# MoE routing index load split over the two pair-row semaphores, with unused parameters and helpers removed

A Trainium2 kernel in raw Bass, reviewed for correctness before it was run.

## The reference

~~~python
import math
import jax, jax.numpy as jnp
from jax import lax
import numpy as np
D_MODEL = 1024
BATCH = 1
SEQ = 512
DEPTH = 1
DEC_BATCH = 8
DEC_SEQ = 16
PAST_LEN = 512
CHUNK = 64
QBLOCK = 128
DA_HEADS = 4
DA_DV = D_MODEL // 2 // DA_HEADS
DA_DH = DA_DV // 2
DA_QK = DA_HEADS * 2 * DA_DH
DA_WIDTH = DA_HEADS * DA_DV
GDN_HEADS = 4
GDN_DV = D_MODEL // 2 // GDN_HEADS
GDN_DK = GDN_DV
GDN_WIDTH = GDN_HEADS * GDN_DV
GDN_QKV = GDN_HEADS * (2 * GDN_DK + GDN_DV)
CONV_W = 4
IN_COLS = 2 * DA_QK + DA_WIDTH + GDN_QKV + 2 * GDN_HEADS + GDN_WIDTH
MIX_WIDTH = DA_WIDTH + GDN_WIDTH
X_HEADS = 4
X_DH = D_MODEL // X_HEADS
N_MEM = 256
N_GROUPS = 4
E_PER_GROUP = 8
N_EXPERTS = N_GROUPS * E_PER_GROUP
TOP_K = 2
D_EXPERT = 256
NORM_EPS = 1e-6
NEG_INF = -1e30
kernel_name = 'hybrid_diffattn_gdn_hmoe_stream_step'
def rmsnorm(x, g):
    xf = x.astype(jnp.float32)
    y = xf * lax.rsqrt(jnp.mean(xf * xf, axis=-1, keepdims=True) + NORM_EPS)
    return (y * g.astype(jnp.float32)).astype(x.dtype)
def l2norm(x):
    xf = x.astype(jnp.float32)
    return xf * lax.rsqrt(jnp.sum(xf * xf, axis=-1, keepdims=True) + NORM_EPS)
def diff_attn_core(q, k, v, q_pos, k_pos, lam):
    s = jnp.einsum('bqhmd,bkhmd->bhmqk', q, k).astype(jnp.float32) * (DA_DH ** -0.5)
    visible = (q_pos[:, None] // CHUNK) >= (k_pos[None, :] // CHUNK)
    p = jax.nn.softmax(jnp.where(visible, s, NEG_INF), axis=-1)
    a = p[:, :, 0] - lam * p[:, :, 1]
    return jnp.einsum('bhqk,bkhe->bqhe', a.astype(v.dtype), v)
def diff_attn_prompt(q, k, v, lam):
    B, T = q.shape[0], q.shape[1]
    nb = T // QBLOCK
    qb = jnp.moveaxis(q.reshape((B, nb, QBLOCK) + q.shape[2:]), 1, 0)
    k_pos = jnp.arange(T)
    def one_block(args):
        q_blk, start = args
        return diff_attn_core(q_blk, k, v, start + jnp.arange(QBLOCK), k_pos, lam)
    o = lax.map(one_block, (qb, jnp.arange(nb) * QBLOCK))
    return jnp.moveaxis(o, 0, 1).reshape((B, T) + o.shape[3:])
def causal_short_conv(x, prev, conv_w):
    T = x.shape[1]
    xp = jnp.concatenate([prev.astype(x.dtype), x], axis=1)
    y = sum(xp[:, j:j + T] * conv_w[j] for j in range(CONV_W))
    return jax.nn.silu(y), xp[:, xp.shape[1] - (CONV_W - 1):]
def gated_delta_rule(q, k, v, g, beta, s0):
    f32 = jnp.float32
    B, T, H, DK = k.shape
    DV = v.shape[-1]
    n = -(-T // CHUNK)
    pad = n * CHUNK - T
    def to_blocks(a):
        a = a.astype(f32)
        a = jnp.pad(a, [(0, 0), (0, pad)] + [(0, 0)] * (a.ndim - 2))
        a = a.reshape((B, n, CHUNK) + a.shape[2:])
        return jnp.moveaxis(a, (1, 2), (0, 3))
    qc = to_blocks(q) * (DK ** -0.5)
    kc, vc, bc = to_blocks(k), to_blocks(v), to_blocks(beta)
    gc = jnp.cumsum(to_blocks(g), axis=-1)
    idx = jnp.arange(CHUNK)
    causal = idx[:, None] >= idx[None, :]
    strict = idx[:, None] > idx[None, :]
    decay = jnp.exp(jnp.where(causal, gc[..., :, None] - gc[..., None, :], NEG_INF))
    kb = kc * bc[..., None]
    lower = jnp.where(strict, jnp.einsum('nbhid,nbhjd->nbhij', kb, kc) * decay, 0.0)
    eye = jnp.eye(CHUNK, dtype=f32)
    t_inv = lax.linalg.triangular_solve(eye + lower, jnp.broadcast_to(eye, lower.shape),
                                        left_side=True, lower=True, unit_diagonal=True)
    u = jnp.einsum('nbhij,nbhjd->nbhid', t_inv, vc * bc[..., None])
    w = jnp.einsum('nbhij,nbhjd->nbhid', t_inv, kb * jnp.exp(gc)[..., None])
    a_intra = jnp.einsum('nbhid,nbhjd->nbhij', qc, kc) * decay
    q_dec = qc * jnp.exp(gc)[..., None]
    k_tail = kc * jnp.exp(gc[..., -1:] - gc)[..., None]
    g_last = jnp.exp(gc[..., -1])
    def block_step(s, xs):
        u_i, w_i, a_i, q_i, kt_i, gl_i = xs
        v_new = u_i - jnp.einsum('bhck,bhkv->bhcv', w_i, s)
        o_i = jnp.einsum('bhck,bhkv->bhcv', q_i, s) + jnp.einsum('bhij,bhjv->bhiv', a_i, v_new)
        s = s * gl_i[..., None, None] + jnp.einsum('bhck,bhcv->bhkv', kt_i, v_new)
        return s, o_i
    s_fin, o = lax.scan(block_step, s0.astype(f32), (u, w, a_intra, q_dec, k_tail, g_last))
    o = jnp.moveaxis(o, (0, 3), (1, 2)).reshape(B, n * CHUNK, H, DV)[:, :T]
    return o, s_fin
def memory_kv(mem, g_mem, w_ck, w_cv):
    B, M = mem.shape[0], mem.shape[1]
    m = rmsnorm(mem, g_mem)
    return ((m @ w_ck).reshape(B, M, X_HEADS, X_DH), (m @ w_cv).reshape(B, M, X_HEADS, X_DH))
def cross_attn(h, mem_k, mem_v, w_cq, w_co):
    B, T, _ = h.shape
    q = (h @ w_cq).reshape(B, T, X_HEADS, X_DH)
    s = jnp.einsum('bqhd,bmhd->bhqm', q, mem_k).astype(jnp.float32) * (X_DH ** -0.5)
    p = jax.nn.softmax(s, axis=-1).astype(h.dtype)
    o = jnp.einsum('bhqm,bmhd->bqhd', p, mem_v)
    return o.reshape(B, T, X_HEADS * X_DH) @ w_co
def hier_moe(x, w_grp, b_grp, w_rt, b_rt, w_gate, w_up, w_down):
    N = x.shape[0]
    grp_prob = jax.nn.softmax((x @ w_grp).astype(jnp.float32) + b_grp.astype(jnp.float32), axis=-1)
    g_top, g_idx = lax.top_k(grp_prob, 1)
    e_logits = ((x @ w_rt).astype(jnp.float32) + b_rt.astype(jnp.float32)).reshape(N, N_GROUPS, E_PER_GROUP)
    in_grp = jnp.take_along_axis(e_logits, g_idx[:, :, None], axis=1)[:, 0]
    e_top, e_idx = lax.top_k(in_grp, TOP_K)
    e_w = jax.nn.softmax(e_top, axis=-1) * g_top
    flat = g_idx * E_PER_GROUP + e_idx
    comb = jnp.sum(jax.nn.one_hot(flat, N_EXPERTS, dtype=jnp.float32) * e_w[..., None], axis=1).astype(x.dtype)
    out = jnp.zeros_like(x)
    for gi in range(N_GROUPS):
        sl = slice(gi * E_PER_GROUP, (gi + 1) * E_PER_GROUP)
        hg = jax.nn.silu(jnp.einsum('nd,edf->nef', x, w_gate[sl])) * jnp.einsum('nd,edf->nef', x, w_up[sl])
        out = out + jnp.einsum('nef,efd->nd', hg * comb[:, sl, None], w_down[sl])
    return out
def trunk_layer(x, mem_k, mem_v, past_k, past_v, conv_prev, s_prev, lam_init,
                g_mix, w_in, lam_q1, lam_k1, lam_q2, lam_k2, g_subln, conv_w, a_log, dt_bias,
                g_gdn_out, w_out, g_cross, w_cq, w_co, g_ffn, w_grp, b_grp, w_rt, b_rt,
                w_gate, w_up, w_down):
    f32 = jnp.float32
    B, T, _ = x.shape
    h = rmsnorm(x, g_mix)
    sizes = (DA_QK, DA_QK, DA_WIDTH, GDN_QKV, GDN_HEADS, GDN_HEADS, GDN_WIDTH)
    cuts = [int(c) for c in np.cumsum(sizes)[:-1]]
    dq, dk, dv, gqkv, ga, gb, gz = jnp.split(h @ w_in, cuts, axis=-1)
    dq = dq.reshape(B, T, DA_HEADS, 2, DA_DH)
    dk = dk.reshape(B, T, DA_HEADS, 2 * DA_DH)
    dv = dv.reshape(B, T, DA_HEADS, DA_DV)
    lam = (jnp.exp(jnp.sum(lam_q1.astype(f32) * lam_k1.astype(f32)))
           - jnp.exp(jnp.sum(lam_q2.astype(f32) * lam_k2.astype(f32))) + lam_init)
    if past_k is None:
        o_da = diff_attn_prompt(dq, dk.reshape(B, T, DA_HEADS, 2, DA_DH), dv, lam)
    else:
        P = past_k.shape[1]
        k_all = jnp.concatenate([past_k.astype(dk.dtype), dk], axis=1).reshape(B, P + T, DA_HEADS, 2, DA_DH)
        v_all = jnp.concatenate([past_v.astype(dv.dtype), dv], axis=1)
        o_da = diff_attn_core(dq, k_all, v_all, P + jnp.arange(T), jnp.arange(P + T), lam)
    o_da = rmsnorm(o_da, g_subln) * (1.0 - lam_init)
    if conv_prev is None:
        conv_prev = jnp.zeros((B, CONV_W - 1, GDN_QKV), x.dtype)
    if s_prev is None:
        s_prev = jnp.zeros((B, GDN_HEADS, GDN_DK, GDN_DV), f32)
    c, conv_new = causal_short_conv(gqkv, conv_prev, conv_w)
    cq, ck, cv = jnp.split(c, [GDN_HEADS * GDN_DK, 2 * GDN_HEADS * GDN_DK], axis=-1)
    cq = l2norm(cq.reshape(B, T, GDN_HEADS, GDN_DK))
    ck = l2norm(ck.reshape(B, T, GDN_HEADS, GDN_DK))
    cv = cv.reshape(B, T, GDN_HEADS, GDN_DV)
    g = -jnp.exp(a_log.astype(f32)) * jax.nn.softplus(ga.astype(f32) + dt_bias.astype(f32))
    beta = jax.nn.sigmoid(gb.astype(f32))
    o_g, s_new = gated_delta_rule(cq, ck, cv, g, beta, s_prev)
    o_g = rmsnorm(o_g.astype(x.dtype), g_gdn_out) * jax.nn.silu(gz.reshape(B, T, GDN_HEADS, GDN_DV))
    mix = jnp.concatenate([o_da.reshape(B, T, DA_WIDTH), o_g.reshape(B, T, GDN_WIDTH)], axis=-1)
    x = x + mix @ w_out
    x = x + cross_attn(rmsnorm(x, g_cross), mem_k, mem_v, w_cq, w_co)
    x = x + hier_moe(rmsnorm(x, g_ffn).reshape(B * T, D_MODEL), w_grp, b_grp, w_rt, b_rt,
                     w_gate, w_up, w_down).reshape(B, T, D_MODEL)
    return x, (dk, dv, conv_new, s_new.astype(x.dtype))
def setup_inputs(seed: int = 0) -> dict:
    key = jax.random.key(seed)
    ks = iter(jax.random.split(key, 48))
    f32 = jnp.float32
    L = DEPTH
    def nrm(shape, scale=1.0):
        return jax.random.normal(next(ks), shape, f32) * scale
    def gain(shape):
        return 1.0 + 0.01 * jax.random.normal(next(ks), shape, f32)
    dt = jnp.exp(jax.random.uniform(next(ks), (L, GDN_HEADS), f32, math.log(1e-3), math.log(1e-1)))
    a_log = jnp.log(jax.random.uniform(next(ks), (L, GDN_HEADS), f32, 1.0, 16.0))
    return {
        'x_prompt': nrm((BATCH, SEQ, D_MODEL)),
        'x_sample': nrm((DEC_BATCH, DEC_SEQ, D_MODEL)),
        'cache_diff_k': nrm((L, DEC_BATCH, PAST_LEN, DA_HEADS, 2 * DA_DH)),
        'cache_diff_v': nrm((L, DEC_BATCH, PAST_LEN, DA_HEADS, DA_DV)),
        'state_gdn_conv': nrm((L, DEC_BATCH, CONV_W - 1, GDN_QKV)),
        'state_gdn': nrm((L, DEC_BATCH, GDN_HEADS, GDN_DK, GDN_DV), 0.1),
        'cache_mem_k': nrm((L, DEC_BATCH, N_MEM, X_HEADS, X_DH)),
        'cache_mem_v': nrm((L, DEC_BATCH, N_MEM, X_HEADS, X_DH)),
        'mem_prompt': nrm((BATCH, N_MEM, D_MODEL)),
        'g_mix': gain((L, D_MODEL)),
        'w_in': nrm((L, D_MODEL, IN_COLS), D_MODEL ** -0.5),
        'lam_q1': nrm((L, DA_DH), 0.1),
        'lam_k1': nrm((L, DA_DH), 0.1),
        'lam_q2': nrm((L, DA_DH), 0.1),
        'lam_k2': nrm((L, DA_DH), 0.1),
        'g_subln': gain((L, DA_DV)),
        'conv_w': nrm((L, CONV_W, GDN_QKV), CONV_W ** -0.5),
        'a_log': a_log,
        'dt_bias': dt + jnp.log(-jnp.expm1(-dt)),
        'g_gdn_out': gain((L, GDN_DV)),
        'w_out': nrm((L, MIX_WIDTH, D_MODEL), MIX_WIDTH ** -0.5),
        'g_cross': gain((L, D_MODEL)),
        'g_mem': gain((L, D_MODEL)),
        'w_ck': nrm((L, D_MODEL, X_HEADS * X_DH), D_MODEL ** -0.5),
        'w_cv': nrm((L, D_MODEL, X_HEADS * X_DH), D_MODEL ** -0.5),
        'w_cq': nrm((L, D_MODEL, X_HEADS * X_DH), D_MODEL ** -0.5),
        'w_co': nrm((L, X_HEADS * X_DH, D_MODEL), (X_HEADS * X_DH) ** -0.5),
        'g_ffn': gain((L, D_MODEL)),
        'w_grp': nrm((L, D_MODEL, N_GROUPS), D_MODEL ** -0.5),
        'b_grp': nrm((L, N_GROUPS), 0.01),
        'w_rt': nrm((L, D_MODEL, N_EXPERTS), D_MODEL ** -0.5),
        'b_rt': nrm((L, N_EXPERTS), 0.01),
        'w_gate': nrm((L, N_EXPERTS, D_MODEL, D_EXPERT), D_MODEL ** -0.5),
        'w_up': nrm((L, N_EXPERTS, D_MODEL, D_EXPERT), D_MODEL ** -0.5),
        'w_down': nrm((L, N_EXPERTS, D_EXPERT, D_MODEL), D_EXPERT ** -0.5),
        'g_final': gain((D_MODEL,)),
    }
def reference(x_prompt, x_sample, cache_diff_k, cache_diff_v, state_gdn_conv, state_gdn,
              cache_mem_k, cache_mem_v, mem_prompt,
              g_mix, w_in, lam_q1, lam_k1, lam_q2, lam_k2, g_subln, conv_w, a_log, dt_bias,
              g_gdn_out, w_out, g_cross, g_mem, w_ck, w_cv, w_cq, w_co, g_ffn,
              w_grp, b_grp, w_rt, b_rt, w_gate, w_up, w_down, g_final):
    xp, xs = x_prompt, x_sample
    pk, pv, pc, ps, pmk, pmv, sk, sv, sc, ss = ([] for _ in range(10))
    for l in range(DEPTH):
        lam_init = 0.8 - 0.6 * math.exp(-0.3 * l)
        lw = (g_mix[l], w_in[l], lam_q1[l], lam_k1[l], lam_q2[l], lam_k2[l], g_subln[l], conv_w[l],
              a_log[l], dt_bias[l], g_gdn_out[l], w_out[l], g_cross[l], w_cq[l], w_co[l], g_ffn[l],
              w_grp[l], b_grp[l], w_rt[l], b_rt[l], w_gate[l], w_up[l], w_down[l])
        mk, mv = memory_kv(mem_prompt, g_mem[l], w_ck[l], w_cv[l])
        xp, (k_p, v_p, c_p, s_p) = trunk_layer(xp, mk, mv, None, None, None, None, lam_init, *lw)
        pk.append(k_p); pv.append(v_p); pc.append(c_p); ps.append(s_p); pmk.append(mk); pmv.append(mv)
        xs, (k_s, v_s, c_s, s_s) = trunk_layer(xs, cache_mem_k[l], cache_mem_v[l], cache_diff_k[l],
                                               cache_diff_v[l], state_gdn_conv[l], state_gdn[l],
                                               lam_init, *lw)
        sk.append(k_s); sv.append(v_s); sc.append(c_s); ss.append(s_s)
    y_prompt = rmsnorm(xp, g_final)
    y_sample = rmsnorm(xs, g_final)
    return (y_prompt, y_sample,
            jnp.stack(pk), jnp.stack(pv), jnp.stack(pc), jnp.stack(ps), jnp.stack(pmk), jnp.stack(pmv),
            jnp.stack(sk), jnp.stack(sv), jnp.stack(sc), jnp.stack(ss))
_drawn_inputs = setup_inputs
def setup_inputs(seed=0):
    import zlib
    import numpy as np
    out = dict(_drawn_inputs(seed))
    spreads = {}
    factors = {'g_subln': 4.47,
     'g_gdn_out': 3.097,
     'g_cross': 6.621,
     'g_mem': 4.96,
     'g_ffn': 2.834,
     'b_grp': 3.818,
     'b_rt': 3.171,
     'g_final': 5.895}
    for name, (base, spread) in spreads.items():
        noise = np.random.default_rng([zlib.crc32(name.encode()), seed]).standard_normal(out[name].shape)
        drawn = base * np.exp(spread * noise) if base else spread * noise
        out[name] = __import__('jax').numpy.asarray(drawn.astype(out[name].dtype))
    for name, factor in factors.items():
        out[name] = (out[name] * factor).astype(out[name].dtype)
    return out
~~~

## The kernel before

This version passed the check below.

Parts that the change does not touch are left out, as marked.

~~~python
from contextlib import ExitStack
import numpy as np
import concourse.bass as bass
from concourse import mybir
F32 = mybir.dt.float32
U32 = mybir.dt.uint32
ALU = mybir.AluOpType
ACT = mybir.ActivationFunctionType
AX = mybir.AxisListType
P = 128
D = 1024
KC = D // P
NT = 5
NTP = 4
SEQ = 512
NB = 8
TB = 16
PAST = 512
H = 4
MEM = 256
CONV = 4
NG, NE, TOPK = 4, 32, 2
EPG = NE // NG
FE = 256
CAP = 80
MAXBLK = (NT * P * TOPK) // CAP + NE
BLKPAD = MAXBLK + 1
NBLK = BLKPAD + 3
NSLOT = NBLK * CAP
NPAIR = TOPK * NT * P
EPS = 1e-6
BIG = 1.0e30
LAM_INIT = 0.8 - 0.6
GW = 3 + SEQ + NB * (TB + 3)
GS = 3 + SEQ
def constant_columns():
# ... lines 37 to 57 left out
    cols["map1"] = (m == 1)[:, None]
    cols["capacities"] = np.repeat(CAP * np.arange(NT * P // CAP)[None] * 1.0, P, 0)
    cols["minus_one"] = np.full((P, 1), -1.0)
    cols["eps"] = np.full((P, 1), EPS)
# ... lines 62 to 68 left out
    slot = np.arange(NSLOT)
    cols["empty"] = np.zeros((P, NBLK))
    cols["empty"][:CAP] = (NPAIR + slot % (2 * CAP)).reshape(CAP, NBLK)
    return {k: np.asarray(v, np.float32) for k, v in cols.items()}
CONST = constant_columns()
# ... lines 74 to 77 left out
NCONST = _at
class Steps:
    def __init__(self, sem, name, names):
        self.groups = []
        self.of = {}
        for i, group in enumerate(names.split("|")):
            group = group.split()
            self.groups.append([sem(f"{name}{i or ''}"), len(group), 0])
            for k, step in enumerate(group):
                assert step not in self.of
                self.of[step] = (i, k)
    def arm(self, eng):
        for sem, n, _ in self.groups:
            eng.sem_inc(sem, 2 * n)
    def wait(self, eng, it, name):
        i, k = self.of[name]
        sem, n, _ = self.groups[i]
        eng.wait_ge(sem, it * n + (k + 1 + 2 * n))
    def done(self, ins, name):
        i, k = self.of[name]
# ... lines 98 to 100 left out
        ins.then_inc(group[0], 1)
    def link(self, eng, ins, it, name):
        self.done(ins, name)
        self.wait(eng, it, name)
def weight_jobs():
    own = lambda what: [(what, t, 0) for t in range(NT)]
# ... lines 107 to 115 left out
JOBS = weight_jobs()
ORDER = [job for group in ("project", "mix", "memory", "cq", "co") for job in JOBS[group]]
NJBANK = 4
def evacuator(n):
    return "dve" if ORDER[n][0] in ("mix", "co") or n % 2 else "act"
TAKEN = {e: np.cumsum([evacuator(n) == e for n in range(len(ORDER))]).tolist() for e in ("act", "dve")}
FIRST_OF = {}
for _n, _job in enumerate(ORDER):
    FIRST_OF.setdefault(_job[0], _n)
LAST_OF = {job[0]: n for n, job in enumerate(ORDER)}
UNIT = {}
# ... lines 127 to 130 left out
):
    UNIT[_u] = _n
WSLOT = 6 * D
def unit_of(job):
    what, a, b = job
    if what == "conv":
        return UNIT[f"conv{a // 4}"]
    if what in ("mix", "mk", "mv", "co"):
        return UNIT[f"{what}{b}"]
    if what == "cq":
        return UNIT[f"cq{a // 4}"]
    return None if what == "gab" else UNIT[what]
GDN_ACT = "stage sq0 sq1 EG eg D DT qT Mt M2 M2t M4 M4t M8 T0 T1 T2 w osq mix"
GDN_PE = ("tokqk tokv cum gcum chq chk kk kq Mt sq2 sq2t x1 sq4 sq4t x2 sq8 x3 "
          "T0 BX0 Y0 T1 BX1 Y1 T2 BX2 Y2 w vn o s oT")
GDN_DVE = ("gb gB gc S SD SU ss ssq qk0 qk1 kT vb be kbg kl ktail L0 L AT M B0 X0 X1 X2 X3 "
           "W0 Y0 B1 W1 Y1 B2 W2 Y2 qd vn sg s oss oms on og oz")
GDN_POOL = "rn orn"
def build_encoder_step(nc, a, upto=99, dump=None):
    ctx = ExitStack()
    with ctx:
        def sb(name, shape, dt=F32):
            return ctx.enter_context(nc.sbuf_tensor("sb_" + name, shape, dt))
        def sem(name):
            return ctx.enter_context(nc.semaphore(name))
        def steps(name, names):
            return Steps(sem, name, names)
        const = sb("const", [P, NCONST])
        x_buf = sb("x", [P, NT * D])
        x = x_buf[:, :].rearrange("p (t d) -> p t d", t=NT)
        act_a = sb("act_a", [P, KC, NT * P])
        act_b = sb("act_b", [P, KC * NT * P])
        attn = sb("attn", [P, 3 * NT * 512])
        conv = sb("conv", [P, 12 * GW])
        gz = sb("gz", [P, NT, 512])
        W = sb("W", [P, 2, WSLOT])
        scr = sb("scr", [P, 3, D])
# ... lines 168 to 184 left out
        dv = attn[:, 5120:7680].rearrange("p (t c) -> p t c", t=NT)
        dk_tok = act_b[:, 0:2560].rearrange("p (t c) -> p t c", t=NT)
        cv = conv[:, :].rearrange("p (m c) -> p m c", m=12)
        bank = [ctx.enter_context(nc.psum_tensor(f"bank{i}", [P, 512], F32)) for i in range(8)]
        def quarters(b):
            return b[:, :].rearrange("p (h c) -> p h c", h=4)
        s_const = sem("const_loaded")
        s_gain = sem("gains_loaded")
        s_x = [sem(f"x_loaded{t}") for t in range(NT)]
        s_w = [sem(f"w_loaded{k}") for k in range(2)]
        s_kv = [sem(f"kv_loaded{k}") for k in range(2)]
        s_hist = sem("conv_history_loaded")
        s_job = sem("jobs_computed")
        s_taken = {"act": sem("jobs_taken_by_act"), "dve": sem("jobs_taken_by_dve")}
        s_out = sem("outputs_stored")
        n_out = [0]
        def taken(eng, n):
            eng.wait_ge(s_taken[evacuator(n)], TAKEN[evacuator(n)][n])
        def all_taken(eng, last, first=None):
            for e in ("act", "dve"):
                if TAKEN[e][last]:
                    eng.wait_ge(s_taken[e], TAKEN[e][last])
        NORMS = {"mix": NT, "mem": 2, "cross": NT, "ffn": NT}
        n_act = {k: steps(f"norm_{k}_act", " ".join(f"sq{t}" for t in range(n))) for k, n in NORMS.items()}
        n_pool = {k: steps(f"norm_{k}_pool", "ms rstd " + " ".join(f"g{t}" for t in range(n) if k == "ffn"))
                  for k, n in NORMS.items()}
        n_dve = {k: steps(f"norm_{k}_dve", " ".join(
            f"xn{t}" + ("" if t == 0 else f" ev{t - 1}a ev{t - 1}b") for t in range(n)) + f" ev{n - 1}a ev{n - 1}b")
            for k, n in NORMS.items()}
        n_pe = {k: steps(f"norm_{k}_pe", " ".join(f"tr{t}a tr{t}b" for t in range(n))) for k, n in NORMS.items()}
        ss = little(8)
        rstd = little(8)
        def norm_act(act, k, src, ready):
            s = n_act[k]
            s.arm(act)
            for t in range(NORMS[k]):
                ready(act, t)
# ... lines 222 to 261 left out
        def run_jobs(pe, names, src):
            for n, job in enumerate(ORDER):
# ... lines 264 to 266 left out
                unit = unit_of(job)
                first = n == 0 or unit_of(ORDER[n - 1]) != unit
                if unit is not None and first:
                    pe.wait_ge(s_w[unit % 2], 16 * W_COUNT[unit])
                if n >= NJBANK:
                    taken(pe, n - NJBANK)
                out = bank[n % NJBANK]
                for c in range(KC):
                    if what in ("dq", "conv", "cq"):
                        cols = slice(0, 512) if jb == 0 else slice(512, 640)
                        m = ja % 4
                        mm = nc.tensor.matmul(out[:, 0:cols.stop - cols.start], slot(unit)[:, c, m * P:(m + 1) * P],
# ... lines 279 to 290 left out
        gab = little(8 * NT)
        def take_jobs(me, eng, names, dst):
            for n, job in enumerate(ORDER):
                if job[0] not in names or evacuator(n) != me:
                    continue
                eng.wait_ge(s_job, n + 1)
                for i, (o, b, scale) in enumerate(dst(job, bank[n % NJBANK])):
                    if job[0] in ("mix", "co"):
# ... lines 299 to 325 left out
        LAST_JOB = {unit_of(job): n for n, job in enumerate(ORDER)}
        def load_weight(eng, name, src, cols):
            n = UNIT[name]
            for s in (das, xs):
                b = n - 2 - s.first_unit
                if 0 <= b < NB:
                    s.pe.wait(eng, b, "pv")
            if n - 2 in LAST_JOB:
                eng.wait_ge(s_job, LAST_JOB[n - 2] + 1)
            eng.dma_start(slot(n), src.rearrange("(c p) n -> p c n", p=P)[:, :, cols]).then_inc(s_w[n % 2], 16)
        lam4 = little(4 * 64)
        lamp = little(2)
# ... lines 338 to 356 left out
        def prep_sync_load(sp):
# ... lines 358 to 363 left out
            for m in range(CONV):
                sp.dma_start(convw[:, :, m], a["conv_w"][0][m].rearrange("(m p) -> p m", p=P),
                             allow_slow_non_contiguous=True).then_inc(s_small, 16)
            sp.dma_start(w_gab[:, :, :], a["w_in"][0].rearrange("(c p) n -> p c n", p=P)[:, :, 3072:3080]).then_inc(s_small, 16)
        N_SMALL = 16 * (4 + 2 + 2 + CONV + 1)
# ... lines 369 to 453 left out
        NY = GW - 3
# ... lines 455 to 469 left out
        UN = NTP * H
# ... lines 471 to 607 left out
        KT = [act_b[:, 0:2048], act_b[:, 2048:4096]]
# ... lines 609 to 634 left out
        da_oT = das.o.rearrange("p (h t) -> p h t", h=H)
        def loop(eng, body):
            body((0, 0), None)
            with eng.Fori(0, NB // 2 - 1) as i:
# ... lines 639 to 649 left out
        def streams_sync(sp, s, ck, cvv):
# ... lines 651 to 666 left out
            with sp.Fori(1, NB // 2) as i:
                one(sp.snap(2 * i), 0)
                one(sp.snap(2 * i + 1), 1)
        def kv_wait(eng, s, b, k):
            eng.wait_ge(s_kv[k], (b - k) * 16 + 32 + kv_base(s))
        def streams_pe(pe, s, ready):
            s.pe.arm(pe)
            ready(pe)
            x_ = s.cross
            def first(b, k):
                kk, _ = kv_slot(s, k)
                kv_wait(pe, s, b, k)
# ... lines 679 to 705 left out
                s.pe.done(mm, "sc")
            def last(b, k):
                _, vv = kv_slot(s, k)
                s.dve.wait(pe, b - 1, "pT")
# ... lines 710 to 738 left out
        def streams_dve(dve, s, ready):
# ... lines 740 to 743 left out
            for k in range(2):
                s.zero.link(dve, nc.vector.memset(s.q[k], 0.0), 0, f"z{k}")
            def first(b, k):
                at = b * TB
                s.pe.wait(dve, b - 2, "sc")
# ... lines 749 to 758 left out
                if x_:
                    s.dve.done(nc.vector.tensor_reduce(s.mx[k][:, 0:1], bank[2][:, 0:MEM], AX.X, ALU.max, negate=True), "mx")
                else:
                    w = C("stream_off")[:, bass.ds(b * P, P)]
# ... lines 763 to 766 left out
                    s.dve.done(nc.vector.scalar_tensor_tensor(s.mx[k][:, 0:1], s.mx[k][:, 1:2], s.mx[k][:, 2:3], C("minus_one"),
                                                              ALU.max, ALU.mult), "mxm")
            def last(b, k):
                if x_:
                    s.act.wait(dve, b, "p")
# ... lines 772 to 782 left out
            def body(f, l):
                if f:
                    first(*f)
                if l:
                    last(*l)
            loop(dve, body)
        def streams_act(act, s, ready):
            x_ = s.cross
            s.act.arm(act)
            ready(act)
            def first(b, k):
                for f in (0, 2):
                    s.pe.wait(act, b, f"f{f}")
# ... lines 796 to 803 left out
                else:
# ... lines 805 to 807 left out
                    s.act.done(nc.scalar.activation(s.P[k][:, 512:640], s.sn, ACT.Exp, bias=s.mx[k][:, 0:1],
                                                    accum_out=s.sum[k][:, 1:2]), "pn")
            def last(b, k):
                s.pe.wait(act, b, "pv")
                dst = act_a if x_ else da_oT
# ... lines 813 to 815 left out
            def body(f, l):
                if f:
                    first(*f)
                if l:
                    last(*l)
            loop(act, body)
        t_pe = steps("da_s_pe", "turn oT")
# ... lines 823 to 825 left out
        def das_out_pe(pe):
            t_pe.arm(pe)
            das.act.wait(pe, NB - 1, "o")
            for h in range(H):
                mm = nc.tensor.transpose(quarters(bank[6])[:, h, :], da_oT[:, h, :], ident)
            t_pe.done(mm, "turn")
            t_dve.wait(pe, 0, "og")
            for h in range(H):
                mm = nc.tensor.transpose(quarters(bank[7])[:, h, :], on[:, h * P:(h + 1) * P], ident)
            t_pe.done(mm, "oT")
        def das_out_act(act):
            t_act.arm(act)
            t_pe.wait(act, 0, "turn")
            t_act.done(nc.scalar.activation(osq, bank[6][:, :], ACT.Square), "sq")
            t_pe.wait(act, 0, "oT")
            t_act.done(nc.scalar.copy(act_a[:, 0:4, SEQ:], quarters(bank[7])), "mix")
        g_act, g_pe, g_dve, g_pool = (steps("gdn_" + e, n) for e, n in
                                      (("act", GDN_ACT), ("pe", GDN_PE), ("dve", GDN_DVE), ("pool", GDN_POOL)))
        s_names_act = GDN_ACT
        gs_act, gs_pe, gs_dve, gs_pool = (steps("gdn_s_" + e, n) for e, n in (
            ("act", "stage0 stage1 stage2 sq0 sq1 EG eg D DT qT Mt M2 M2t M4 M4t M8 w osq mix"),
            ("pe", "tokqk tokv cum gcum chq chk kk kq Mt sq2 sq2t x1 sq4 sq4t x2 sq8 x3 w oT"),
            ("dve", "gb gB gc S SD SU ss ssq qk0 qk1 kT vb be kbg kl ktail L0 L AT M X0 X1 X2 X3 qd oss oms on og oz"),
            ("pool", GDN_POOL)))
        gh_pe = steps("gdn_state_pe", "vn o s")
        gh_dve = steps("gdn_state_dve", "wM qM vn vM sg s0 s1")
        s_state = sem("states_loaded")
        def at512(base, i, n=512):
            return base[:, i * 512:i * 512 + n]
        stage = attn[:, 0:1536].rearrange("p (m t) -> p m t", m=12)
        qk_tok = attn[:, 1536:2560]
        qT, kT, vb, kbg, ktail, EG, SD, DT, S_, AT = (attn[:, 2560 + 512 * i:3072 + 512 * i] for i in range(10))
        gB, L, M, Mt, M2, M2t, X, Bm, T_, Wb = (x_buf[:, 512 * i:512 * i + 512] for i in range(10))
        scr_ = scr[:, :, :].rearrange("p a b -> p (a b)")
        wTn, qdT, vnew, gon, gsq = (scr_[:, 512 * i:512 * i + 512] for i in range(5))
        gsq2 = scr_[:, 2048:3072]
        state = act_b[:, 4096:4608]
        states = act_b[:, 0:4096].rearrange("p (h b v) -> p h b v", h=H, b=NB)
        wM = attn[:, 0:1024].rearrange("p (b t) -> p b t", b=NB)
        qM = qk_tok.rearrange("p (b t) -> p b t", b=NB)
        vM = x_buf[:, 1024:2048].rearrange("p (b t) -> p b t", b=NB)
        g_t, b_t, gc, eg, be, kl, goss = (little(4) for _ in range(7))
        rqk = little(8)
        def m4(name):
            return C(name, 4)
        def mul4(pe, out, lhs, rhs, start=True, stop=True):
            for h in range(H):
                mm = nc.tensor.matmul(quarters(out)[:, h, :], h4(lhs)[:, h, :], h4(rhs)[:, h, :], start=start, stop=stop)
# ... lines 874 to 878 left out
        def gdn_pe_tile(pe, t, sample):
# ... lines 880 to 890 left out
            sd.wait(pe, t, "gB")
            s.done(nc.tensor.matmul(bank[3][:, 0:4], cum, g_t, start=True, stop=True), "cum")
            for h in range(H):
                mm = nc.tensor.matmul(quarters(bank[4])[:, h, :], h4(gB)[:, h, :], cum, start=True, stop=True)
            s.done(mm, "gcum")
            sd.wait(pe, t, "qk1")
# ... lines 897 to 933 left out
        def gdn_pe_prompt(pe):
            g_pe.arm(pe)
            def tile(t):
# ... lines 937 to 939 left out
                for h in range(H):
                    nc.tensor.matmul(quarters(bank[7])[:, h, :], h4(X)[:, h, :], h4(vb)[:, h, :], start=True, stop=False)
                    mm = nc.tensor.matmul(quarters(bank[7])[:, h, :], h4(wTn)[:, h, :], h4(state)[:, h, :], start=False, stop=True)
                g_pe.done(mm, "vn")
                g_dve.wait(pe, t, "vn")
                for h in range(H):
                    nc.tensor.matmul(quarters(bank[0])[:, h, :], h4(qdT)[:, h, :], h4(state)[:, h, :], start=True, stop=False)
                    mm = nc.tensor.matmul(quarters(bank[0])[:, h, :], h4(AT)[:, h, :], h4(vnew)[:, h, :], start=False, stop=True)
                g_pe.done(mm, "o")
# ... lines 949 to 1215 left out
        def xp_dve(dve):
            x_dve.arm(dve)
            for u in range(NTP + 1):
                if u < NTP:
                    x_pe.wait(dve, u, "sc")
                    for g in range(2):
                        ins = nc.vector.tensor_reduce(xmx[u % 2][:, 2 * g:2 * g + 2],
                                                      bank[2 * (u % 2) + g][:, :].rearrange("p (h m) -> p h m", h=2), AX.X, ALU.max, negate=True)
                        x_dve.done(ins, f"m{g}")
                if u >= 1:
# ... lines 1226 to 1234 left out
        def xp_act(act):
            x_act.arm(act)
            for u in range(NTP + 1):
                if u < NTP:
# ... lines 1239 to 1241 left out
                    for h in range(H):
                        c = slice(MEM * (h % 2), MEM * (h % 2) + MEM)
                        x_act.done(nc.scalar.activation(xP[q][:, MEM * h:MEM * h + MEM], bank[2 * q + h // 2][:, c], ACT.Exp,
                                                        bias=xmx[q][:, h:h + 1], accum_out=xsum[q][:, h:h + 1]), f"p{h}")
# ... lines 1246 to 1267 left out
        cnt, nblk, ends, starts, one32 = (rs(NE) for _ in range(5))
        capq = rs(NE, NT * P // CAP)
        cmp_ = rs(BLKPAD + 1, NE)
        blk_e = rs(BLKPAD + 1)
        cmp2, n_rounds = rs((BLKPAD + 1) // 2), rs(1)
        pair_f, over_f, token_f = rs(NBLK), rs(NBLK), rs(NBLK)
        assert at_r[0] <= 5120
        at_u = [5120]
# ... lines 1276 to 1278 left out
        slots_u = us(2 * NT)
        pair_u = us(2 * NT)
        table_u = us(64)
        empty_u = us(64)
        pair_all = us(64)
        token_all = us(64)
        token_col, pair_col = [us(1), us(1)], [us(1), us(1)]
        r_pe = steps("route_pe", "lg cum")
        r_act = steps("route_act", "ge ee")
        r_dve = steps("route_dve",
                      "lg gmax gs ge4 gsum gtop gq gq2 gidx msk0 msk1 ml m1 d1 q1 q1b i1 oh1 ml2 m2 d2 q2 q2b i2 oh2 "
                      "dm w0 w1a w1 w2 A cnt pos capq nblk one ends starts base slotv s1a s1 s2a s2 su1 su2 "
                      "pair empty cmp blk min tab cmp2 nr tabn pf p1 p2 p3 p4 token")
        s_route = sem("route_weights_loaded")
        s_bias = sem("group_bias_loaded")
        s_zero = sem("indices_cleared")
        s_hrow = sem("h_rows_stored")
        s_scat = [sem(f"indices_stored{i}") for i in range(2 * NT)]
        s_idx = sem("indices_loaded")
        def route_pe(pe):
            r_pe.arm(pe)
            pe.wait_ge(s_route, 64)
            n_dve["ffn"].wait(pe, 0, f"ev{NT - 1}b")
            taken(pe, LAST_OF["co"])
            for t in range(NT):
                for c in range(KC):
                    mm = nc.tensor.matmul(bank[0][:, 36 * t:36 * t + 36], act_a[:, c, t * P:(t + 1) * P], w_route[:, c, :],
                                          start=c == 0, stop=c == KC - 1)
            r_pe.done(mm, "lg")
            r_dve.wait(pe, 0, "A")
            for t in range(NT):
                for s in range(t + 1):
                    mm = nc.tensor.matmul(bank[1][:, NE * t:NE * t + NE], C("cum_p") if s == t else C("ones"), A[:, s, :],
                                          start=s == 0, stop=s == t)
            for s in range(NT):
                mm = nc.tensor.matmul(bank[1][:, NE * NT:NE * NT + NE], C("ones"), A[:, s, :], start=s == 0, stop=s == NT - 1)
            r_pe.done(mm, "cum")
# ... lines 1316 to 1321 left out
        def route_dve(dve):
# ... lines 1323 to 1365 left out
            L_(tt(pos, bank[1][:, 0:NE * NT].rearrange("p (t n) -> p t n", t=NT), A, ALU.subtract), "pos")
            nc_ = NT * P // CAP
            L_(tt(capq, cnt.unsqueeze(2).to_broadcast([P, NE, nc_]), C("capacities").unsqueeze(1).to_broadcast([P, NE, nc_]), ALU.is_gt), "capq")
            L_(red(nblk, capq, AX.X, ALU.add), "nblk")
            L_(nc.vector.memset(one32, 1.0), "one")
            L_(nc.vector.tensor_tensor_scan(ends, one32, nblk, 0.0, ALU.mult, ALU.add), "ends")
            L_(tt(starts, ends, nblk, ALU.subtract), "starts")
            L_(ts(starts, starts, float(CAP), None, ALU.mult), "base")
            L_(tt(slotv, pos, row(starts, NE), ALU.add), "slotv")
            for k, oh, sl in ((1, oh1, sl1), (2, oh2, sl2)):
# ... lines 1376 to 1379 left out
            r_dve.done(nc.vector.tensor_copy(pair_u, C("pair")), "pair")
            r_dve.done(nc.vector.tensor_copy(empty_u[:, 0:NBLK], C("empty")), "empty")
            nb = BLKPAD + 1
            L_(tt(cmp_, C("block").unsqueeze(2).to_broadcast([P, nb, NE]), ends.unsqueeze(1).to_broadcast([P, nb, NE]), ALU.is_ge), "cmp")
# ... lines 1384 to 1386 left out
            L_(tt(cmp2, ends[:, NE - 1:NE].to_broadcast([P, nb // 2]), C("block")[:, 0:nb:2], ALU.is_gt), "cmp2")
            L_(red(n_rounds, cmp2, AX.X, ALU.add), "nr")
            r_dve.done(nc.vector.tensor_copy(table_u[:, 0:1], n_rounds), "tabn")
        def ffn_rows_pool(pool):
            s = n_pool["ffn"]
            pool.wait_ge(s_route, 64)
            xs.act.wait(pool, NB - 1, "o")
            for t in range(NT):
                n_dve["ffn"].wait(pool, 0, f"xn{t}")
                s.done(nc.gpsimd.tensor_tensor(h_row[:, t, :], scr[:, t % 2, :], gffn_row, ALU.mult), f"g{t}")
        def route_pool(pool):
            pool.wait_ge(s_zero, 16)
            r_dve.wait(pool, 0, "pair")
            for i in range(2 * NT):
                pool.indirect_dma_start(a["slot_pair"], bass.IndirectOffsetOnAxis(slots_u[:, i:i + 1], 0), pair_u[:, i:i + 1], None)\
                    .then_inc(s_scat[i], 16)
            for i in range(2 * NT):
                pool.wait_ge(s_scat[i], 16)
            pool.dma_start(pair_all[0:CAP, 0:NBLK], a["slot_pair"].rearrange("(b s) o -> s (b o)", s=CAP),
                           allow_slow_non_contiguous=True).then_inc(s_idx, 16)
            pool.wait_ge(s_hrow, 16 * NT)
        xg = [act_a[:, :, :].rearrange("p c t -> p (c t)")[:, 1024 * i:1024 * i + 1024] for i in range(2)]
        xgT = [act_b[:, 640 * i:640 * i + 640].rearrange("p (c s) -> p c s", c=KC) for i in range(2)]
        sgate = [act_b[:, 1280 + 160 * i:1440 + 160 * i] for i in range(2)]
        hT = [act_b[:, 1600 + 160 * i:1760 + 160 * i].rearrange("p (f s) -> p f s", f=2) for i in range(2)]
        yb = [act_b[:, 2048 + 1024 * i:3072 + 1024 * i] for i in range(2)]
        e_pe = steps("moe_pe", "tr0 tr1 gate up d0 d1")
        e_act = steps("moe_act", "x0 silu y0")
        e_dve = steps("moe_dve", "ix | x1 h pc y1")
        s_ew = [sem(f"expert_loaded{k}") for k in range(2)]
        s_xg = [sem(f"tokens_gathered{k}") for k in range(2)]
        s_y = [sem(f"pair_rows_stored{k}") for k in range(2)]
        s_go = sem("indirect_dma_may_go")
        def rounds(eng):
            r_dve.wait(eng, 0, "tabn")
            return eng.value_load(table_u[0:1, 0:1], min_val=1, max_val=(BLKPAD + 1) // 2)
        def moe_sync(sp):
            n = rounds(sp)
            with sp.Fori(0, n) as i:
                for k in range(2):
                    j = sp.snap(2 * i + k)
                    e = sp.value_load(table_u[0:1, bass.ds(j + 1, 1)], min_val=0, max_val=NE - 1)
                    e_pe.wait(sp, j - 2, "d1")
                    w = W[:, k, :]
                    for m, name in enumerate(("w_gate", "w_up")):
                        sp.dma_start(w[:, 2048 * m:2048 * m + 2048].rearrange("p (c f) -> p c f", c=KC),
                                     a[name][0][bass.ds(e, 1)].rearrange("o (c p) f -> p (o c) f", p=P)).then_inc(s_ew[k], 16)
                    sp.dma_start(w[:, 4096:6144].rearrange("p (f d) -> p f d", f=2),
                                 a["w_down"][0][bass.ds(e, 1)].rearrange("o (f p) d -> p (o f) d", p=P)).then_inc(s_ew[k], 16)
        def moe_pool(pool):
            def gather(j, k):
                e_pe.wait(pool, j - 2, "tr1")
                e_dve.wait(pool, j, "ix")
                pool.sem_inc(s_go, 1)
                pool.indirect_dma_start(xg[k][0:CAP, :], None, a["h_rows"], bass.IndirectOffsetOnAxis(token_col[k][0:CAP, :], 0))\
                    .then_inc(s_xg[k], 16)
            n = rounds(pool)
            for k in range(2):
                gather(k, k)
            with pool.Fori(0, n) as i:
                for k in range(2):
# ... lines 1448 to 1450 left out
                    pool.sem_inc(s_go, 1)
                    pool.indirect_dma_start(a["pair_rows"], bass.IndirectOffsetOnAxis(pair_col[k][0:CAP, :], 0), yb[k][0:CAP, :], None)\
                        .then_inc(s_y[k], 16)
                    gather(j + 2, k)
        def moe_pe(pe):
            e_pe.arm(pe)
            n = rounds(pe)
            with pe.Fori(0, n) as i:
                for k in range(2):
                    j = pe.snap(2 * i + k)
                    pe.wait_ge(s_xg[k], i * 16 + 16)
                    for g, s, name in ((0, e_act, "x0"), (1, e_dve, "x1")):
                        s.wait(pe, j - 1, name)
                        for c in range(4):
                            mm = nc.tensor.transpose(bank[g][:, c * CAP:(c + 1) * CAP], xg[k][0:CAP, (4 * g + c) * P:(4 * g + c + 1) * P],
                                                     ident[0:CAP, 0:CAP])
                        e_pe.done(mm, f"tr{g}")
                    e_act.wait(pe, j, "x0")
# ... lines 1469 to 1471 left out
                    for m, name in enumerate(("gate", "up")):
                        w = W[:, k, 2048 * m:2048 * m + 2048].rearrange("p (c f) -> p c f", c=KC)
                        for f in range(2):
                            for c in range(KC):
                                mm = nc.tensor.matmul(bank[2 + m][:, CAP * f:CAP * f + CAP], w[:, c, f * P:(f + 1) * P], xgT[k][:, c, :],
                                                      start=c == 0, stop=c == KC - 1)
                        e_pe.done(mm, name)
                    e_dve.wait(pe, j, "h")
                    w = W[:, k, 4096:6144].rearrange("p (f d) -> p f d", f=2)
                    for g, s, name in ((0, e_act, "y0"), (1, e_dve, "y1")):
                        s.wait(pe, j - 1, name)
                        for f in range(2):
                            mm = nc.tensor.matmul(bank[4 + g][0:CAP, :], hT[k][:, f, :], w[:, f, 512 * g:512 * g + 512], start=f == 0, stop=f == 1)
                        e_pe.done(mm, f"d{g}")
        def moe_act(act):
            e_act.arm(act)
            n = rounds(act)
            with act.Fori(0, n) as i:
                for k in range(2):
                    j = act.snap(2 * i + k)
                    e_pe.wait(act, j, "tr0")
                    e_act.done(nc.scalar.copy(xgT[k][:, 0:4, :], bank[0][:, 0:4 * CAP].rearrange("p (c s) -> p c s", c=4)), "x0")
                    e_pe.wait(act, j, "gate")
                    e_act.done(nc.scalar.activation(sgate[k], bank[2][:, 0:2 * CAP], ACT.Silu), "silu")
                    e_pe.wait(act, j, "d0")
                    act.wait_ge(s_y[k], i * 16)
                    e_act.done(nc.scalar.copy(yb[k][0:CAP, 0:512], bank[4][0:CAP, :]), "y0")
        def moe_dve(dve):
            e_dve.arm(dve)
            n = rounds(dve)
            dve.wait_ge(s_idx, 16)
            rows = slice(0, CAP)
            ts = nc.vector.tensor_scalar
            pf, ov, tf = pair_f[rows], over_f[rows], token_f[rows]
            r_dve.link(dve, nc.vector.tensor_copy(pf, pair_all[rows, 0:NBLK]), 0, "pf")
            r_dve.link(dve, ts(ov, pf, float(NT * P), -float(NT * P), ALU.is_ge, ALU.mult), 0, "p1")
            r_dve.link(dve, nc.vector.tensor_tensor(tf, pf, ov, ALU.add), 0, "p2")
            r_dve.link(dve, ts(ov, pf, float(NPAIR), -float(NT * P), ALU.is_ge, ALU.mult), 0, "p3")
            r_dve.link(dve, nc.vector.tensor_tensor(tf, tf, ov, ALU.add), 0, "p4")
            r_dve.link(dve, nc.vector.tensor_copy(token_all[rows, 0:NBLK], tf), 0, "token")
            def columns(j, k):
                e_dve.done(nc.vector.tensor_copy(token_col[k][rows, :], token_all[rows, bass.ds(j, 1)]), "ix")
            for k in range(2):
                columns(k, k)
            with dve.Fori(0, n) as i:
                for k in range(2):
                    j = dve.snap(2 * i + k)
                    ahead = dve.snap(2 * i + (k + 2))
                    e_pe.wait(dve, j, "tr1")
                    e_dve.done(nc.vector.tensor_copy(xgT[k][:, 4:8, :], bank[1][:, 0:4 * CAP].rearrange("p (c s) -> p c s", c=4)), "x1")
                    columns(ahead, k)
                    e_pe.wait(dve, j, "up")
                    e_act.wait(dve, j, "silu")
                    e_dve.done(nc.vector.tensor_tensor(hT[k][:, :, :].rearrange("p f s -> p (f s)"), bank[3][:, 0:2 * CAP], sgate[k], ALU.mult), "h")
                    dve.wait_ge(s_y[k], i * 16)
                    e_dve.done(nc.vector.tensor_copy(pair_col[k][rows, :], pair_all[rows, bass.ds(j, 1)]), "pc")
                    e_pe.wait(dve, j, "d1")
                    e_dve.done(nc.vector.tensor_copy(yb[k][0:CAP, 512:1024], bank[5][0:CAP, :]), "y1")
        Wf = W[:, :, :].rearrange("p a b -> p (a b)")
        back = [Wf[:, 1024 * i:1024 * i + 1024] for i in range(2 * NT)]
        gfin_row = Wf[:, 10240:11264]
        s_back = [sem(f"rows_back{i}") for i in range(2 * NT)]
        s_gfin = sem("g_final_loaded")
        f_dve = steps("final_dve", "x1 x2")
        f2_dve = steps("final_norm_dve", "xn y")
        f_act = steps("final_act", "sq")
        f_pool = steps("final_pool", "ms rn")
        s_store = [sem(f"y_stored{i}") for i in range(2)]
        def final_pool(pool):
            n = rounds(pool)
            for k in range(2):
                pool.wait_ge(s_y[k], n * 16)
            for k in range(2):
                pool.wait_ge(s_xg[k], n * 16 + 16)
            e_pe.wait(pool, 2 * n - 1, "d1")
            pool.sem_inc(s_go, 1)
            for i in range(2 * NT):
                pool.dma_start(back[i], a["pair_rows"][i * P:(i + 1) * P, :]).then_inc(s_back[i], 16)
            f_pool.arm(pool)
            f_act.wait(pool, NT - 1, "sq")
            f_pool.link(pool, nc.gpsimd.tensor_scalar(rstd[:, 0:NT], ss[:, 0:NT], 1.0 / D, EPS, ALU.mult, ALU.add), 0, "ms")
            f_pool.done(nc.gpsimd.tensor_tensor(rstd[:, 0:NT], rstd[:, 0:NT], C("minus_half")[:, 0:NT], ALU.pow), "rn")
        def final_dve(dve):
            f_dve.arm(dve)
            for t in range(NT):
                for k, w in ((0, w1), (1, w2)):
                    dve.wait_ge(s_back[t + NT * k], 16)
                    f_dve.link(dve, nc.vector.scalar_tensor_tensor(x[:, t, :], back[t + NT * k], w[:, t:t + 1], x[:, t, :], ALU.mult, ALU.add),
                               t, f"x{k + 1}")
            f2_dve.arm(dve)
# ... lines 1562 to 1573 left out
        def final_sync(sp):
# ... lines 1575 to 1582 left out
            sp.wait_ge(s_store[1], 16 * 2)
        def store(eng, dst, src):
            n_out[0] += 16
            eng.dma_start(dst, src).then_inc(s_out, 16)
        block = ctx.enter_context(nc.Block())
        w_in = a["w_in"][0]
        def cols(i):
            return slice(512 * i, 512 * i + 512)
        def rest_dst(job, b):
            what, ja, jb = job
# ... lines 1593 to 1599 left out
        def _(sp):
# ... lines 1601 to 1604 left out
            for i, n in enumerate(("g_mix", "g_mem", "g_cross", "g_ffn")):
                sp.dma_start(gains[:, i, :], a[n][0].rearrange("(c p) -> p c", p=P), allow_slow_non_contiguous=True).then_inc(s_gain, 16)
            load_weight(sp, "dq", w_in, cols(0))
            load_weight(sp, "dk", w_in, cols(1))
# ... lines 1609 to 1611 left out
            for i in range(3):
                load_weight(sp, f"conv{i}", w_in, cols(3 + i))
            load_weight(sp, "gz", w_in, slice(3080, 3592))
            for t in range(NT):
                for what, src, out in (("dk", dk_tok, "new_diff_k"), ("dv", dv, "new_diff_v")):
# ... lines 1617 to 1660 left out
            r_dve.wait(sp, 0, "empty")
            sp.dma_start(a["slot_pair"].rearrange("(p f) o -> p (f o)", p=CAP), empty_u[0:CAP, 0:NSLOT // CAP]).then_inc(s_zero, 16)
            moe_sync(sp)
            final_sync(sp)
# ... lines 1665 to 1772 left out
SCRATCH = {"h_rows": ((NT * P, D), F32), "slot_pair": ((NSLOT, 1), U32), "pair_rows": ((NPAIR + 2 * CAP, D), F32)}
OUTPUTS = [
# ... lines 1775 to 1781 left out
def kernel(**inputs):
# ... lines 1783 to 1790 left out
    for name, value in arrays.items():
        aps[name] = nc.dram_tensor(name, value.shape, _mybir.dt.from_np(value.dtype), kind="ExternalInput").ap()
    for name, shape in OUTPUTS:
        aps[name] = nc.dram_tensor(name, shape, F32, kind="ExternalOutput").ap()
    for name, (shape, dt) in SCRATCH.items():
        aps[name] = nc.dram_tensor(name, shape, dt, kind="Internal").ap()
# ... lines 1797 to 1800 left out
~~~

## The change

The table of pair indices is read back from DRAM in two column halves. Each half signals the semaphore that later counts the pair-row scatters of its block parity, so no separate semaphore is needed for the load. Every wait on those semaphores moves up by one DMA, that is by 16, to count the load first. The change also drops arguments and helpers of the builder that are no longer used.

~~~diff
--- before.py
+++ after.py
@@ -145,9 +145,9 @@
           "T0 BX0 Y0 T1 BX1 Y1 T2 BX2 Y2 w vn o s oT")
 GDN_DVE = ("gb gB gc S SD SU ss ssq qk0 qk1 kT vb be kbg kl ktail L0 L AT M B0 X0 X1 X2 X3 "
            "W0 Y0 B1 W1 Y1 B2 W2 Y2 qd vn sg s oss oms on og oz")
 GDN_POOL = "rn orn"
-def build_encoder_step(nc, a, upto=99, dump=None):
+def build_encoder_step(nc, a):
     ctx = ExitStack()
     with ctx:
         def sb(name, shape, dt=F32):
             return ctx.enter_context(nc.sbuf_tensor("sb_" + name, shape, dt))
@@ -199,9 +199,9 @@
         s_out = sem("outputs_stored")
         n_out = [0]
         def taken(eng, n):
             eng.wait_ge(s_taken[evacuator(n)], TAKEN[evacuator(n)][n])
-        def all_taken(eng, last, first=None):
+        def all_taken(eng, last):
             for e in ("act", "dve"):
                 if TAKEN[e][last]:
                     eng.wait_ge(s_taken[e], TAKEN[e][last])
         NORMS = {"mix": NT, "mem": 2, "cross": NT, "ffn": NT}
@@ -840,19 +840,16 @@
             t_pe.wait(act, 0, "oT")
             t_act.done(nc.scalar.copy(act_a[:, 0:4, SEQ:], quarters(bank[7])), "mix")
         g_act, g_pe, g_dve, g_pool = (steps("gdn_" + e, n) for e, n in
                                       (("act", GDN_ACT), ("pe", GDN_PE), ("dve", GDN_DVE), ("pool", GDN_POOL)))
-        s_names_act = GDN_ACT
         gs_act, gs_pe, gs_dve, gs_pool = (steps("gdn_s_" + e, n) for e, n in (
             ("act", "stage0 stage1 stage2 sq0 sq1 EG eg D DT qT Mt M2 M2t M4 M4t M8 w osq mix"),
             ("pe", "tokqk tokv cum gcum chq chk kk kq Mt sq2 sq2t x1 sq4 sq4t x2 sq8 x3 w oT"),
             ("dve", "gb gB gc S SD SU ss ssq qk0 qk1 kT vb be kbg kl ktail L0 L AT M X0 X1 X2 X3 qd oss oms on og oz"),
             ("pool", GDN_POOL)))
         gh_pe = steps("gdn_state_pe", "vn o s")
         gh_dve = steps("gdn_state_dve", "wM qM vn vM sg s0 s1")
         s_state = sem("states_loaded")
-        def at512(base, i, n=512):
-            return base[:, i * 512:i * 512 + n]
         stage = attn[:, 0:1536].rearrange("p (m t) -> p m t", m=12)
         qk_tok = attn[:, 1536:2560]
         qT, kT, vb, kbg, ktail, EG, SD, DT, S_, AT = (attn[:, 2560 + 512 * i:3072 + 512 * i] for i in range(10))
         gB, L, M, Mt, M2, M2t, X, Bm, T_, Wb = (x_buf[:, 512 * i:512 * i + 512] for i in range(10))
@@ -1293,9 +1290,8 @@
         s_bias = sem("group_bias_loaded")
         s_zero = sem("indices_cleared")
         s_hrow = sem("h_rows_stored")
         s_scat = [sem(f"indices_stored{i}") for i in range(2 * NT)]
-        s_idx = sem("indices_loaded")
         def route_pe(pe):
             r_pe.arm(pe)
             pe.wait_ge(s_route, 64)
             n_dve["ffn"].wait(pe, 0, f"ev{NT - 1}b")
@@ -1401,10 +1397,12 @@
                 pool.indirect_dma_start(a["slot_pair"], bass.IndirectOffsetOnAxis(slots_u[:, i:i + 1], 0), pair_u[:, i:i + 1], None)\
                     .then_inc(s_scat[i], 16)
             for i in range(2 * NT):
                 pool.wait_ge(s_scat[i], 16)
-            pool.dma_start(pair_all[0:CAP, 0:NBLK], a["slot_pair"].rearrange("(b s) o -> s (b o)", s=CAP),
-                           allow_slow_non_contiguous=True).then_inc(s_idx, 16)
+            for k in range(2):
+                half = slice(k * NBLK // 2, (k + 1) * NBLK // 2)
+                pool.dma_start(pair_all[0:CAP, half], a["slot_pair"].rearrange("(b s) o -> s (b o)", s=CAP)[:, half],
+                               allow_slow_non_contiguous=True).then_inc(s_y[k], 16)
             pool.wait_ge(s_hrow, 16 * NT)
         xg = [act_a[:, :, :].rearrange("p c t -> p (c t)")[:, 1024 * i:1024 * i + 1024] for i in range(2)]
         xgT = [act_b[:, 640 * i:640 * i + 640].rearrange("p (c s) -> p c s", c=KC) for i in range(2)]
         sgate = [act_b[:, 1280 + 160 * i:1440 + 160 * i] for i in range(2)]
@@ -1414,9 +1412,9 @@
         e_act = steps("moe_act", "x0 silu y0")
         e_dve = steps("moe_dve", "ix | x1 h pc y1")
         s_ew = [sem(f"expert_loaded{k}") for k in range(2)]
         s_xg = [sem(f"tokens_gathered{k}") for k in range(2)]
-        s_y = [sem(f"pair_rows_stored{k}") for k in range(2)]
+        s_y = [sem(f"pairs_loaded_rows_stored{k}") for k in range(2)]
         s_go = sem("indirect_dma_may_go")
         def rounds(eng):
             r_dve.wait(eng, 0, "tabn")
             return eng.value_load(table_u[0:1, 0:1], min_val=1, max_val=(BLKPAD + 1) // 2)
@@ -1493,14 +1491,15 @@
                     e_act.done(nc.scalar.copy(xgT[k][:, 0:4, :], bank[0][:, 0:4 * CAP].rearrange("p (c s) -> p c s", c=4)), "x0")
                     e_pe.wait(act, j, "gate")
                     e_act.done(nc.scalar.activation(sgate[k], bank[2][:, 0:2 * CAP], ACT.Silu), "silu")
                     e_pe.wait(act, j, "d0")
-                    act.wait_ge(s_y[k], i * 16)
+                    act.wait_ge(s_y[k], i * 16 + 16)
                     e_act.done(nc.scalar.copy(yb[k][0:CAP, 0:512], bank[4][0:CAP, :]), "y0")
         def moe_dve(dve):
             e_dve.arm(dve)
             n = rounds(dve)
-            dve.wait_ge(s_idx, 16)
+            for k in range(2):
+                dve.wait_ge(s_y[k], 16)
             rows = slice(0, CAP)
             ts = nc.vector.tensor_scalar
             pf, ov, tf = pair_f[rows], over_f[rows], token_f[rows]
             r_dve.link(dve, nc.vector.tensor_copy(pf, pair_all[rows, 0:NBLK]), 0, "pf")
@@ -1522,9 +1521,9 @@
                     columns(ahead, k)
                     e_pe.wait(dve, j, "up")
                     e_act.wait(dve, j, "silu")
                     e_dve.done(nc.vector.tensor_tensor(hT[k][:, :, :].rearrange("p f s -> p (f s)"), bank[3][:, 0:2 * CAP], sgate[k], ALU.mult), "h")
-                    dve.wait_ge(s_y[k], i * 16)
+                    dve.wait_ge(s_y[k], i * 16 + 16)
                     e_dve.done(nc.vector.tensor_copy(pair_col[k][rows, :], pair_all[rows, bass.ds(j, 1)]), "pc")
                     e_pe.wait(dve, j, "d1")
                     e_dve.done(nc.vector.tensor_copy(yb[k][0:CAP, 512:1024], bank[5][0:CAP, :]), "y1")
         Wf = W[:, :, :].rearrange("p a b -> p (a b)")
@@ -1539,9 +1538,9 @@
         s_store = [sem(f"y_stored{i}") for i in range(2)]
         def final_pool(pool):
             n = rounds(pool)
             for k in range(2):
-                pool.wait_ge(s_y[k], n * 16)
+                pool.wait_ge(s_y[k], n * 16 + 16)
             for k in range(2):
                 pool.wait_ge(s_xg[k], n * 16 + 16)
             e_pe.wait(pool, 2 * n - 1, "d1")
             pool.sem_inc(s_go, 1)
~~~

## The check

The check is the build for the chip, then a run in the instruction-level simulator with its race detector on. The run must end, and the outputs must be finite and agree with the reference within bounds. The ways it can end:

A. it passes
B. a data race: two accesses to the same memory (SBUF, PSUM or DRAM) that nothing orders, a PSUM bank conflict among them
C. a semaphore race: a wait that different increments can meet, or an increment or clear that is not ordered with a wait and can change what the wait sees
D. deadlock or hang: instructions wait on each other for ever, whether the build finds the cycle, the simulator stops, or the run times out
E. NaN or inf turns up in an output or on the way
F. wrong values: finite, but they differ from the reference by more than the check allows
G. a read of memory that was never written or still holds another tile's data, or an access out of bounds
H. the build refuses the kernel: no space, an operand or instruction that the hardware rules do not allow, or a check of the builder such as low-precision accumulation
I. the chip stops the program with an error

## The review, before the run

**Split load.** `MAXBLK` is 1280 // 80 + 32 = 48, so `BLKPAD` is 49 and `NBLK` is 52. `slice(k * NBLK // 2, (k + 1) * NBLK // 2)` parses as `(k*52)//2`, which gives 0:26 and 26:52. The halves cover all 52 columns with no overlap. The source becomes an [80, 52] view before it is sliced, and the destination `pair_all[0:CAP, half]` has the same [80, 26] shape and dtype. Both DMAs keep `allow_slow_non_contiguous=True`, and each has half the descriptors of the old load.

**Order before the load.** Both DMAs follow the pool queue's waits on all ten `s_scat[i]`. The scatters follow `s_zero`. The second load needs no wait of its own, because the same sequencer has already passed them all.

**Readers of `pair_all`.** The first is `tensor_copy(pf, pair_all[rows, 0:NBLK])`, which needs both halves, and DVE now waits for `s_y[0] >= 16` and `s_y[1] >= 16`. The loop's `pair_col` copy at column `j` comes later on that engine. Block parity and half differ (odd `j` can lie in 0:26), but the opening waits cover both halves, so this is harmless.

**Counts on `s_y[k]`.** The load gives 16, and each trip's scatter for that `k` gives 16. At the top of trip `i` the full count is 16 + 16·i, which is what ACT and DVE wait for with `i * 16 + 16`. In trip 0 this is 16, the load alone. In trip 1 it is 32, the load plus scatter 0, so `yb[k]` and `pair_col[k]` are free to be overwritten. At the end the count is 16·n + 16, and `final_pool` waits for `n * 16 + 16` before it reads `pair_rows`. A leftover `i * 16` would have let a scatter still be in flight; all three such waits shown were moved.

**Can another increment satisfy a wait?** This is the main danger when two kinds of DMA share a semaphore. The Trainium skill's page on DMA warns that two DMAs in flight on one semaphore can fill each other's count. Here scatter 0 of parity `k` reads `pair_col[k]` and both halves of `yb[k]`. DVE writes its share only after waiting for 16 on both semaphores, and ACT writes `y0` only after `s_y[k] >= 16`. The load has therefore fully landed before scatter 0 is issued. The scatter of trip `i` likewise needs writes that come after the wait for 16·i + 16. At most one DMA per semaphore is ever outstanding, and using two semaphores keeps the two loads apart.

**Deadlock.** The loads are issued in `route_pool`, ahead of `moe_pool`, and depend on nothing from the expert loop. The new nonzero wait of ACT and DVE in trip 0 is met by work already issued. The pool's first gathers wait for `ix`, which needs only the loads.

**Builder.** `s_y` is defined after the body of `route_pool`, but as a closure variable it is looked up when the function runs, in the block built at the end. Expressions of the form `i * 16 + 16` and `n * 16 + 16` were already used for `s_xg`. One semaphore fewer is allocated.

**Indices.** `columns(ahead, k)` reaches at most 2·25 + 1 = 51, the last column, which the second half loads. PSUM use and numerics are unchanged.

**Removed names.** `upto`, `dump`, `first`, `s_names_act`, `at512` and `s_idx` have no remaining use in the code shown. A use in an omitted line would stop the build with a name or argument error.

The place that deserves the least trust is the double use of `s_y`, by a plain load and by indirect scatters in a loop. The counts and the dependency chain close it.

A 91%, B 2%, C 3%, D 1%, E 0.5%, F 0.5%, G 0.5%, H 1%, I 0.5%.

Forecast: A.

## The result

The version passed the check.

## Which parts matter

Each of these was run through the same check:

- the change without its part at lines 1526 to 1543 (from `dve.wait_ge(s_y[k], i * 16)`) of the kernel before: passed the check

## Why

The version passed, so the new counts on `s_y` are sound as far as this check can tell.

**Coverage of the load.** `NBLK` is 52, so `slice(k * NBLK // 2, (k + 1) * NBLK // 2)` gives columns 0:26 and 26:52. The first reader, `tensor_copy(pf, pair_all[rows, 0:NBLK])`, needs both halves. The opening DVE loop `dve.wait_ge(s_y[k], 16)` over both `k` orders them. Waiting only for `k = 0` would leave columns 26:52 unordered against that read, and waiting only for `k = 1` would leave columns 0:26 to whatever orders two DMAs of one queue (neither was run).

**Load and scatter on one semaphore.** The load brings `s_y[k]` to 16 and each trip's scatter adds 16. At the ACT wait in trip i, `i * 16 + 16` therefore means the load and the i earlier scatters of that `k`: 16 in trip 0, 32 in trip 1. A scatter reads `yb[k]`, whose first half ACT writes only after that wait. One DMA per semaphore is thus outstanding at a time, and early increments of a later scatter cannot fill the count of an earlier one. The pool's own waits before the scatter are among the lines left out, so that link rests on the data the scatter needs. If ACT waited for 32 in trip 0, it would wait for a scatter that needs ACT's own output (not run).

**The end.** `final_pool` waits for `n * 16 + 16`, the load plus n scatters, before it reads `pair_rows`.

**What the run with a part left out decides.** That part holds both the DVE wait before `pc` and the `s_y` wait in `final_pool`. Without it, DVE waits for `i * 16` and `final_pool` for `n * 16`, one DMA too few, and the kernel still passed. These two moves are thus not needed for this check. ACT's wait and the two opening DVE waits kept their new values in that run.

The code offers a likely reason. For each `k`, the pool issues the scatter of block j and then `gather(j + 2, k)`. PE waits for the gather with `pe.wait_ge(s_xg[k], i * 16 + 16)`, and the copy into `pair_col[k]` follows PE's `up` of that block. The copy therefore comes after a gather issued behind the previous scatter of the same `k`. Likewise `final_pool` also waits for `s_xg[k]` at `n * 16 + 16`, which includes the last gather, issued behind the last scatter.

The Trainium skill's page on DMA says a completion increment lands only after every earlier write from that engine, and that all 16 engines post it for a DMA issued from GpSimd. Under that rule the gather's full count covers the earlier scatter. No run shows that the race detector reasons this way; a coarser rule would also fit.

The same path reaches ACT's `y0`, since `d0` follows the gather too. Whether ACT's wait could also have stayed at `i * 16` is not run, and there it would also bear on the counting of increments.

**Removed names.** The build passed, so no omitted line that it ran needed `upto`, `dump`, `first`, `s_names_act`, `at512` or `s_idx`.

The evidence does not settle which ordering saved the partial version, nor which single moved wait, if any, the check would demand.

## On a chip

The full version waits for the complete count of each load and scatter on `s_y` before the steps shown that depend on it, which the Trainium skill's page on DMA names as the sign that all data has landed. Nothing shown ran on a chip. For the partial version, a chip would need the gather's completion to cover the earlier scatter: the same page's account of the increment supports this, yet its rule for authors is to wait on the earlier DMA's own semaphore.

## The review in hindsight

The forecast was right. The deciding step was to count `s_y[k]` trip by trip, 16 for the load and 16 per scatter, and to show that "At most one DMA per semaphore is ever outstanding", which closed the danger of mixing two kinds of DMA on one semaphore. Checking both halves against the opening DVE waits also held.

There is one claim that the evidence does not bear out: "A leftover `i * 16` would have let a scatter still be in flight". That looked at `s_y` alone. The run that left the DVE and `final_pool` waits at their old values passed. The shown code holds a second path that was not followed: the pool issues `gather(j + 2, k)` after the scatter, PE waits on `s_xg[k]`, and `final_pool` also waits for `s_xg[k]` at `n * 16 + 16`. Tracing it would have shown those two moved waits as probably redundant for this check. The sentence did not affect the letter.

## What to carry to other kernels

When a second kind of DMA joins a semaphore, recount every wait over every trip, and where a wait counts the new DMA but not the next one on that semaphore, show that the new DMA has fully landed before the next one is issued. When judging whether a wait is needed, follow the other semaphores that reach the same point: here two waits that were one DMA short still passed. A pass without a wait does not make it superfluous on a chip; the rule named above asks for a wait on the earlier DMA's own full count.
